# A change to a kernel

A Trainium2 kernel in Tile. Each change is traced through the code before it is run; then its result is given, and at the end why.

## The inputs

From the reference program:

~~~python
D_MODEL = 2048
BATCH = 1
SEQ = 512
DEPTH = 1
CHUNK = 64
N_META = 16
D_RWKV = 1024
RWKV_HEAD = 64
N_RWKV_HEADS = D_RWKV // RWKV_HEAD
D_DECAY_LORA = 64
D_AAA_LORA = 64
D_CONV = 1024
CONV_GROUP = 64
CONV_WIDTH = 3
RMS_EPS = 1e-6
LNX_EPS = 64e-5
RW_COLS = 4 * D_RWKV + D_DECAY_LORA + D_AAA_LORA
CV_COLS = 4 * D_CONV
IN_COLS = RW_COLS + CV_COLS
D_MIX = D_RWKV + D_CONV
kernel_name = "hymba_rwkv7_shortconv_block"
_drawn_inputs = setup_inputs
def setup_inputs(seed: int = 0) -> dict:
    key = jax.random.key(seed)
    ks = jax.random.split(key, 20)
    f32 = jnp.float32
    x = jax.random.normal(ks[0], (BATCH, SEQ, D_MODEL), f32)
    meta_tokens = jax.random.normal(ks[1], (N_META, D_MODEL), f32)
    norm_in_g = 1.0 + 0.05 * jax.random.normal(ks[2], (DEPTH, D_MODEL), f32)
    w_in = jax.random.normal(ks[3], (DEPTH, D_MODEL, IN_COLS), f32) * D_MODEL ** -0.5
    mu_shift = jax.random.uniform(ks[4], (DEPTH, RW_COLS), f32)
    w0 = jax.random.uniform(ks[5], (DEPTH, D_RWKV), f32, minval=-6.0, maxval=1.0)
    w_lora_up = jax.random.normal(ks[6], (DEPTH, D_DECAY_LORA, D_RWKV), f32) * D_DECAY_LORA ** -0.5
    a0 = 0.1 * jax.random.normal(ks[7], (DEPTH, D_RWKV), f32)
    a_lora_up = jax.random.normal(ks[8], (DEPTH, D_AAA_LORA, D_RWKV), f32) * D_AAA_LORA ** -0.5
    k_k = 0.85 + 0.05 * jax.random.normal(ks[9], (DEPTH, D_RWKV), f32)
    k_a = 1.0 + 0.05 * jax.random.normal(ks[10], (DEPTH, D_RWKV), f32)
    r_k = 0.1 * jax.random.normal(ks[11], (DEPTH, N_RWKV_HEADS, RWKV_HEAD), f32)
    lnx_g = 1.0 + 0.05 * jax.random.normal(ks[12], (DEPTH, D_RWKV), f32)
    lnx_b = 0.01 * jax.random.normal(ks[13], (DEPTH, D_RWKV), f32)
    conv_w = jax.random.normal(ks[14], (DEPTH, CONV_WIDTH, D_CONV), f32) * CONV_WIDTH ** -0.5
    w_out = jax.random.normal(ks[15], (DEPTH, D_MIX, D_MODEL), f32) * D_MIX ** -0.5
    norm_f_g = 1.0 + 0.05 * jax.random.normal(ks[16], (D_MODEL,), f32)
    return {"x": x, "meta_tokens": meta_tokens, "norm_in_g": norm_in_g, "w_in": w_in,
            "mu_shift": mu_shift, "w0": w0, "w_lora_up": w_lora_up, "a0": a0,
            "a_lora_up": a_lora_up, "k_k": k_k, "k_a": k_a, "r_k": r_k,
            "lnx_g": lnx_g, "lnx_b": lnx_b, "conv_w": conv_w, "w_out": w_out,
            "norm_f_g": norm_f_g}
def setup_inputs(seed=0):
    import zlib
    import numpy as np
    out = dict(_drawn_inputs(seed))
    spreads = {}
    factors = {'w_lora_up': 3.754,
     'a0': 5.063,
     'k_k': 12.272,
     'k_a': 3.761,
     'lnx_g': 3.981,
     'lnx_b': 28.445}
    for name, (base, spread) in spreads.items():
        noise = np.random.default_rng([zlib.crc32(name.encode()), seed]).standard_normal(out[name].shape)
        drawn = base * np.exp(spread * noise) if base else spread * noise
        out[name] = __import__('jax').numpy.asarray(drawn.astype(out[name].dtype))
    for name, factor in factors.items():
        out[name] = (out[name] * factor).astype(out[name].dtype)
    return out
~~~

## The kernel

This version passes the check below. Parts that the changes do not touch are left out, as marked.

~~~python
from contextlib import ExitStack, nullcontext
import numpy as np
import concourse.bass as bass
import concourse.tile as tile
from concourse import mybir
from concourse._compat import with_exitstack
F32 = mybir.dt.float32
F32R = mybir.dt.float32r
I32 = mybir.dt.int32
AF = mybir.ActivationFunctionType
ALU = mybir.AluOpType
AX = mybir.AxisListType
PSUM = bass.MemoryType.PSUM
DRAM = bass.MemoryType.DRAM
P = 128
DM = 2048
KT = DM // P
SEQ = 512
META = 16
L = SEQ + META
CH = 64
NCH = SEQ // CH + 1
LP = NCH * CH
NPAIR = 8
ALPHA = -0.3032653298563167
RMS_EPS = 1e-6
LNX_EPS = 64e-5
C_ID, C_GM, C_BM, C_HS, C_ON = 0, 128, 384, 512, 514
C_N = 515
V_NG, V_MU, V_W0, V_A0, V_KK, V_KA, V_LG, V_LB, V_RK, V_CW = 0, 16, 49, 57, 65, 73, 81, 89, 97, 105
V_N = 129
BLK = CH * 16 + 16
OPW = 9 * CH
O_AR, O_KK, O_BR, O_X, O_V, O_B, O_K = 0, 128, 256, 320, 384, 448, 512
SCR = NCH * 8 * BLK + 64
FW = dict(
    evac=34, start=1062, lora=2200, gram=8000, gram_b=13500, gram2=5500, misc=2000, v=2000, vt=1000, solve=24500, solve_first=30000,
    tr=3200, lev=3000, cp=4200, out=1500, begin=19500, p=2900, u=2900, s=5200, last=3700, mix=2600,
)
AHEAD, WEIGHTS = 6000, 3000
SLOT, XROW, OUT_AT = 1152, 640, 112
# ... lines 42 to 64 left out
def hymba_kernel(ctx: ExitStack, tc: tile.TileContext, xt, xtok, front, w_in, w_out, pv, lup, cst, msk, gf, out):
    nc = tc.nc
    ctx.enter_context(tc.manual_schedule(engines={mybir.EngineType.PE}))
    cp = ctx.enter_context(tc.tile_pool(name="cp", bufs=1))
    dp = ctx.enter_context(tc.tile_pool(name="dp", bufs=2, space=DRAM))
    wp = ctx.enter_context(tc.tile_pool(name="wp", bufs=3))
    pvt = cp.tile([P, V_N], F32, name="pvt")
    mhalf = cp.tile([P, 8], F32, name="mhalf")
    nc.gpsimd.memset(mhalf, -0.5)
    opd = [dp.tile([NCH * P * OPW], F32, tag=f"opd{j}", name=f"opd{j}", bufs=1) for j in range(NPAIR)]
    rbd = [dp.tile([P, SEQ], F32, tag=f"rbd{j}", name=f"rbd{j}", bufs=1) for j in range(NPAIR)]
    gated = [dp.tile([P, SEQ], F32, tag=f"gated{j}", name=f"gated{j}", bufs=1) for j in range(NPAIR)]
    yd = dp.tile([2 * NPAIR * CH, SEQ], F32, tag="yd", name="yd", bufs=1)
    mixd = {j: dp.tile([P, SEQ], F32, tag=f"mixd{j}", name=f"mixd{j}", bufs=1) for j in range(NPAIR, KT)}
    def col(off, i=0):
        return pvt[:, off + i : off + i + 1]
    def rsqrt(y, v):
        nc.gpsimd.tensor_tensor(out=y, in0=v, in1=mhalf[:, 0 : v.shape[1]], op=ALU.pow)
# ... lines 83 to 94 left out
    N_IN = len(stream)
    def column(j):
        what = plan[j][0]
        return {"B": 0, "gc": 0, "v": 80, "g": 80, "h": 80}.get(what, 16)
# ... lines 99 to 101 left out
    def slot(name, at):
        t = wp.tile([P, SLOT], F32R, tag="w", name=name, bufs=6)
        return t[:, at : at + 512], t[:, at + 512 : at + 1024]
    def slot_of(q):
        if q >= 2 * N_IN:
            return slot(f"w{q}", OUT_AT)
        n = q // 2
        return slot(f"w{q}", column(n % 4 if n < 8 else n // 2))
    def split_w(q, rq, eng):
        hi, lo = slot_of(q)
        nc.scalar.copy(hi, rq)
        low[q] = eng.tensor_tensor(out=lo, in0=rq, in1=hi.bitcast(F32), op=ALU.subtract).ins
        quarters[q] = (hi, lo)
    def prefetch(upto):
        while state["next"] < min(upto, len(stream) if chain else N_IN):
            j = state["next"]
            raw = chain[j - N_IN] if j >= N_IN else wp.tile([P, 1024], F32, tag="raw", name=f"wr{j}", bufs=3)
            state["dma"] = nc.sync.dma_start(raw, stream[j]).ins
            with tc.high_priority(offset=WEIGHTS):
                for q in range(2):
                    split_w(2 * j + q, raw[:, q * 512 : (q + 1) * 512], nc.gpsimd if q and 10 < j < N_IN else nc.vector)
            state["next"] = j + 1
    keep = ctx.enter_context(tc.tile_pool(name="keep", bufs=1, side="right"))
    ph2 = ExitStack()
    cq = ph2.enter_context(tc.tile_pool(name="cq", bufs=1, side="right", reuse_waits="tile"))
    ph1 = ExitStack()
    xp = ph1.enter_context(tc.tile_pool(name="xp", bufs=1))
    xh = xp.tile([P, KT, XROW], F32R, name="xh")
    xl = xp.tile([P, KT, XROW], F32R, name="xl")
    rs = xp.tile([P, L], F32, name="rs")
    la = cq.tile([P, 2, L], F32R, name="la")
    ones = cq.tile([P, P + 2], F32R, name="ones")
    omm = cq.tile([P, 33], F32, name="omm")
    hv = cq.tile([P, 6, 8], F32, name="hv")
    hl = cp.tile([P, 2, 8], F32, name="hl")
    smask = cq.tile([P, NCH, CH], F32, name="smask")
    cs = cq.tile([P, C_N], F32, name="cs")
    ms = cq.tile([P, CH], I32, name="ms")
    ident = cs[:, C_ID : C_ID + P]
    gmask = cs[:, C_GM : C_GM + 256].rearrange("p (h c) -> p h c", h=2)
    pm = ph1.enter_context(tc.tile_pool(name="pm", bufs=4, space=PSUM))
    pz = ph1.enter_context(tc.tile_pool(name="pz", bufs=2, space=PSUM))
    pi = ph1.enter_context(tc.tile_pool(name="pi", bufs=1, space=PSUM))
    scr_x = [dp.tile([SCR], F32, tag=f"sx{b}", name=f"sx{b}", bufs=1) for b in range(2)]
    tp = ph1.enter_context(tc.tile_pool(name="tp", bufs=1))
    def tr(name, dt=F32):
        return cq.tile([P, LP], dt, tag="tr", name=name, bufs=5)
    def tm(name):
        return tp.tile([P, L], F32, tag="tm", name=name, bufs=3)
    warm = tp.tile([P, 1], F32, name="warm")
    nc.gpsimd.memset(warm, 0.0)
    cold = tp.tile([P, 512], F32, tag="tm", name="cold", bufs=3)
    nc.vector.memset(cold, 0.0)
    pwarm = pi.tile([P, 512], F32, tag="ser", name="pwarm")
    for _ in range(2):
        nc.tensor.matmul(pwarm, cold[:, 0:P], cold, start=True, stop=True)
    accd = cq.tile([P, L], F32, tag="k", name="accd")
    raw = {}
    def view(tag, n):
        dims = {
            "v": [P, LP], "vs": [P, NCH, CH], "ar": [P, NCH, 2, CH], "bk": [P, NCH, 3, CH], "g": [P, SEQ],
            "r0": [P, SEQ], "xT0": [P, NCH, CH], "xT1": [P, NCH, CH], "e1": [P, NCH, CH + 1], "bt": [P, 2, NCH - 1, CH],
        }.get(tag, [P, 2, NCH, P])
        t = cq.tile(dims, F32, tag=tag, name=f"in_{tag}")
        return bass.AP(tensor=t.tensor, offset=t.offset, ap=[list(t.ap[0]), [1, n]])
    def load_x(tag, a, n):
        t = view(tag, n * L)
        nc.sync.dma_start(t.rearrange("p (k l) -> p k l", k=n), xt[:, a : a + n, :])
        for k in range(n):
            raw[a + k] = t[:, k * L : (k + 1) * L]
    def split_x(kt, cols=slice(0, L)):
        gain = ng[:, kt : kt + 1]
        nc.scalar.activation(xh[:, kt, cols], raw[kt][:, cols], AF.Copy, scale=gain)
        return nc.vector.scalar_tensor_tensor(
            out=xl[:, kt, cols], in0=raw[kt][:, cols], scalar=gain, in1=xh[:, kt, cols].bitcast(F32),
            op0=ALU.mult, op1=ALU.subtract,
        ).ins
    def square_x(kt, first=False):
        sq = accd if first else tr(f"sqx{kt}")[:, 0:L]
        nc.scalar.activation(sq, raw[kt], AF.Square)
        if not first:
            nc.vector.tensor_tensor(out=accd, in0=accd, in1=sq, op=ALU.add)
    def load_w(n, tag):
        t = view(tag, 512)
        nc.sync.dma_start(t, stream[n][:, 512:1024])
        return t
    def split_piece(n, a, t):
        hi, lo = quarters[2 * n]
        cols = slice(a, a + t.shape[1])
        nc.scalar.copy(hi[:, cols], t)
        nc.vector.tensor_tensor(out=lo[:, cols], in0=t, in1=hi[:, cols].bitcast(F32), op=ALU.subtract)
    for n in range(4):
        quarters[2 * n] = slot_of(2 * n)
    F0, F1, F2 = KT + P + L, 4 * P + L, 8 * P + 2 * L
    fr = [view("bt", F0), view("r0", 3 * P), view("bk", F1), view("gt0", F2)]
    o = 0
    for t in fr:
        nc.sync.dma_start(t, front[:, o : o + t.shape[1]])
        o += t.shape[1]
    ng = fr[0]
    raw[0], raw[1] = fr[0][:, KT + P : F0], fr[2][:, 4 * P : F1]
    for k in range(2):
        raw[2 + k] = fr[3][:, 8 * P + k * L : 8 * P + (k + 1) * L]
    later_w = [load_w(0, "g")]
    load_x("gt1", 4, 4)
    later_w += [load_w(1, "xT1"), load_w(2, "e1"), load_w(3, "xT0")]
    nc.scalar.activation(warm, warm, AF.Tanh)
    load_x("ar", 8, 2)
    load_x("v", 10, 1)
    load_x("vs", 11, 1)
    nc.sync.dma_start(pvt, pv)
    with tc.manual_schedule(engines={mybir.EngineType.DVE, mybir.EngineType.Activation}):
        split_piece(0, 0, fr[0][:, KT : KT + P])
        split_x(0, slice(0, L // 2))
        split_x(0, slice(L // 2, L))
        for n in (1, 2, 3):
            split_piece(n, 0, fr[1][:, (n - 1) * P : n * P])
        split_x(1)
        for n in range(4):
            split_piece(n, P, fr[2][:, n * P : (n + 1) * P])
        for kt in (2, 3):
            split_x(kt)
            if kt == 2:
                for n in range(4):
                    split_piece(n, 2 * P, fr[3][:, 2 * n * P : 2 * (n + 1) * P])
        split_w(1, later_w[0], nc.vector)
        for kt in range(4, 8):
            split_x(kt)
        split_w(3, later_w[1], nc.vector)
        square_x(2, True)
        square_x(3)
        for n in (2, 3):
            split_w(2 * n + 1, later_w[n], nc.vector)
        square_x(0)
        square_x(1)
        head = split_x(8)
    with tc.issue_after(head):
        state["next"] = 4
        prefetch(6)
        for kt in range(9, 12):
            split_x(kt)
            square_x(kt - 5)
        load_x("gt0", 12, 4)
        for kt in range(12, KT):
            split_x(kt)
            square_x(kt - 5)
        for kt in range(KT - 5, KT):
            square_x(kt)
    nc.sync.dma_start(cs, cst)
    nc.sync.dma_start(ms, msk)
    zt = tm("zt")
    nc.gpsimd.memset(zt, 0.0)
    for b in range(2):
        for o, n in ((0, 293), (293, 292)):
            nc.sync.dma_start(scr_x[b][P * o : P * (o + n)].rearrange("(p f) -> p f", p=P), zt[:, 0:n])
    nc.gpsimd.memset(smask, 1.0)
    nc.gpsimd.memset(smask[:, :, 0:1], 0.0)
    with tc.issue_after(head):
        nc.vector.tensor_scalar(
            out=omm, in0=pvt[:, V_MU : V_MU + 33], scalar1=-1.0, scalar2=1.0, op0=ALU.mult, op1=ALU.add
        )
        for d, off in (
            (hv[:, 0], V_W0), (hv[:, 1], V_A0), (hv[:, 2], V_KK), (hv[:, 3], V_KA),
            (hv[:, 5], V_RK), (hl[:, 0], V_LG), (hl[:, 1], V_LB),
        ):
            nc.vector.tensor_scalar(
                out=d, in0=pvt[:, off : off + 8], scalar1=0.5, scalar2=None, op0=ALU.mult
            )
        nc.vector.tensor_scalar(
            out=hv[:, 4], in0=pvt[:, V_KA : V_KA + 8], scalar1=-0.5, scalar2=1.0, op0=ALU.mult, op1=ALU.add
        )
    nc.scalar.copy(ones, cs[:, C_BM : C_BM + P + 2])
    HALF = SEQ // 2
    FULL = ((0, HALF), (HALF, L))
    TAIL = ((0, HALF), (HALF, SEQ + 2))
    REAL = ((0, SEQ),)
    PLACED = ((0, SEQ, META), (SEQ, SEQ + 2, META - 2), (SEQ + 2, L, 0))
    def steps(ps, ranges, k4, q, ks=range(4), rs_=range(2)):
        hi, lo = quarters[q]
        for r, (a, b) in enumerate(ranges):
            if r not in rs_:
                continue
            for k in ks:
                kt = 4 * k4 + k
                w = slice(k * P, (k + 1) * P)
                for n, (ww, xx) in enumerate(((hi, xh), (hi, xl), (lo, xh))):
                    nc.tensor.matmul(
                        ps[r], ww[:, w], xx[:, kt, a:b], start=(kt == 0 and n == 0), stop=(kt == KT - 1 and n == 2)
                    )
                    yield (b - a) * 0.43
    def banks(ranges, name, pool, tag):
        return [pool.tile([P, b - a], F32, tag=tag, name=f"ps_{name}_{r}") for r, (a, b) in enumerate(ranges)]
    def main(j, ranges, name):
        prefetch(2 * j + 4)
        ps = banks(ranges, name, pm, "main")
        for k4 in range(4):
            if k4 == 1:
                prefetch(2 * j + 5)
            for r in (1, 0) if name[0] == "k" else range(len(ranges)):
                yield from steps(ps, ranges, k4, 4 * j + k4, rs_=(r,))
        return ps
    def scaled(ranges, ps, dst, base):
        for (a, b), p in zip(ranges, ps):
            for c, d, t in PLACED:
                c0, d0 = max(a, c), min(b, d)
                if c0 < d0:
                    o = t + c0 - c - base
                    nc.vector.tensor_tensor(
                        out=dst[:, o : o + d0 - c0], in0=p[:, c0 - a : d0 - a], in1=rs[:, c0:d0], op=ALU.mult
                    )
    def shift_full(ps, m, name, dst):
        pr = cq.tile([P, L + 1], F32, tag="pr", name=f"pr_{name}", bufs=2)
        nc.gpsimd.memset(pr[:, 0:1], 0.0)
        scaled(FULL, ps, pr, -1)
        sh = tm(f"sh_{name}")[:, 0:L]
        nc.scalar.activation(sh, pr[:, 0:L], AF.Copy, scale=col(V_MU, m))
        for (a, b), d in dst:
            nc.vector.scalar_tensor_tensor(
                out=d, in0=pr[:, a + 1 : b + 1], scalar=omm[:, m : m + 1], in1=sh[:, a:b], op0=ALU.mult, op1=ALU.add
            )
    def shift_real(ps, m, name, dst):
        pr = cq.tile([P, L + 1], F32, tag="pr", name=f"pr_{name}", bufs=2)
        scaled(TAIL, ps, pr, 14)
        sh = tm(f"sh_{name}")[:, 0:SEQ]
        nc.scalar.activation(sh, pr[:, 1 : SEQ + 1], AF.Copy, scale=col(V_MU, m))
        nc.vector.scalar_tensor_tensor(
            out=dst, in0=pr[:, 2 : SEQ + 2], scalar=omm[:, m : m + 1], in1=sh, op0=ALU.mult, op1=ALU.add
        )
    def padded(t):
        return (((0, META), t[:, 0:META]), ((META, L), t[:, CH:LP]))
    def gate(g, name):
        th = tm(f"th_{name}")[:, 0:SEQ]
        nc.scalar.activation(th, g, AF.Tanh, scale=0.5)
        nc.vector.scalar_tensor_tensor(out=g, in0=th, scalar=1.0, in1=g, op0=ALU.add, op1=ALU.mult)
    def use_lora(ps):
        pre = tm("lora_pre")[:, 0:L]
        shift_full(ps, 32, "lora", (((0, L), pre),))
        th = tr("lora_th")[0:64, 0:L]
        al = tr("lora_al")[0:64, 0:L]
        nc.scalar.activation(th, pre[0:64], AF.Tanh)
        nc.vector.tensor_copy(al, pre[64:128])
        for j, t in enumerate((th, al)):
            nc.scalar.copy(la[0:64, j], t)
            nc.vector.tensor_tensor(out=la[64:128, j], in0=t, in1=la[0:64, j].bitcast(F32), op=ALU.subtract)
    got = {}
    def behind_of(what):
        return tc.issue_after(state.pop(what)) if what in state else nullcontext()
    def use(what, i, ps):
        if what == "lora":
            use_lora(ps)
        elif what in ("k", "v"):
            t = cq.tile([P, LP], F32, tag=what, name=f"{what}{i}")
            nc.gpsimd.memset(t[:, META:CH], 0.0)
            shift_full(ps, tile_of[what] + i, f"{what}{i}", padded(t))
            got[what, i] = t
        elif what in ("r", "g"):
            t = cq.tile([P, SEQ], F32, tag=f"r{i % 2}" if what == "r" else "g", name=f"{what}{i}")
            shift_real(ps, tile_of[what] + i, f"{what}{i}", t)
            if what == "g":
                gate(t, f"r{i}")
                later(14000, lambda: nc.sync.dma_start(gated[i], t))
            got[what, i] = t
        elif what == "C":
            u = tm(f"u{i}")
            scaled(TAIL, ps, u, 14)
            got[what, i] = u
        elif what == "h":
            u = got["C", i]
            hh = tm(f"hh{i}")
            with behind_of("turned"):
                scaled(TAIL, ps, hh, 14)
            n = SEQ + 2
            nc.gpsimd.tensor_tensor(out=u[:, 0:n], in0=u[:, 0:n], in1=hh[:, 0:n], op=ALU.mult)
            cv = tp.tile([P, SEQ], F32, tag="cw", name=f"cv{i}")
            nc.scalar.activation(cv, u[:, 0:SEQ], AF.Copy, scale=col(V_CW, i))
            for j in (1, 2):
                nc.vector.scalar_tensor_tensor(
                    out=cv, in0=u[:, j : j + SEQ], scalar=col(V_CW, 8 * j + i), in1=cv, op0=ALU.mult, op1=ALU.add
                )
            got[what, i] = cv
            if i == 0:
                nc.gpsimd.tensor_tensor(out=cv, in0=cv, in1=got["B", 0], op=ALU.mult)
        elif what == "B":
            b = tm(f"b{i}")[:, 0:SEQ] if i else cq.tile([P, SEQ], F32, name="b0")
            with behind_of("split"):
                scaled(REAL, ps, b, META)
            got[what, i] = b
            if i:
                nc.gpsimd.tensor_tensor(out=got["h", i], in0=got["h", i], in1=b, op=ALU.mult)
        else:
            cv = got["h", i]
            g = tm(f"gc{i}")[:, 0:SEQ]
            with behind_of("split"):
                scaled(REAL, ps, g, META)
            gate(g, f"c{i}")
            o = direct.get(8 + i, cv)
            nc.vector.scalar_tensor_tensor(out=o, in0=cv, scalar=0.5, in1=g, op0=ALU.mult, op1=ALU.mult)
            if o is cv:
                later(9000, lambda: nc.sync.dma_start(mixd[8 + i], cv))
        ready.add((what, i))
    ready = set()
    direct = {}
    def token_scale_sums():
        pss = pi.tile([P, 8], F32, tag="misc", name="pss")
        for j, (a, b) in enumerate(((0, 128), (128, 256), (256, 384), (384, 512), (512, L))):
            nc.tensor.matmul(pss[0 : b - a, j : j + 1], accd[:, a:b], cs[:, C_ON : C_ON + 1], start=True, stop=True)
        var = tp.tile([P, 3, 8], F32, tag="nv", name="var0")
        nc.gpsimd.memset(var[:, 0], 1.0)
# ... lines 410 to 413 left out
        yb = cq.tile([P, 5, P], F32, tag="gt0", name="yb")
        for a, b in ((0, 4), (4, 5)):
            rsqrt(var[:, 1, a:b], var[:, 0, a:b])
            nc.gpsimd.tensor_copy(yb[:, a:b], var[:, 1, a:b].unsqueeze(2).to_broadcast([P, b - a, P]))
        return yb
    def token_scale(yb, part):
        prs = pi.tile([P, 512], F32, tag="misc", name="prs")
        if part == 0:
            for j in range(4):
                nc.tensor.transpose(prs[:, j * P : (j + 1) * P], yb[:, j], ident)
            nc.vector.tensor_copy(rs[:, 0:512], prs)
        else:
            nc.tensor.transpose(prs[:, 0:META], yb[0:META, 4], ident[0:META, 0:META])
            nc.vector.tensor_copy(rs[:, 512:L], prs[:, 0:META])
    def mains():
        pa = banks(FULL, "lora", pm, "main")
        pb = banks(FULL, "k0", pz, "tz")
        pc = banks(TAIL, "r0", pm, "main")
        pd = [pi.tile([P, SEQ], F32, tag="ser", name="ps_B0")]
        four = ((pa, FULL), (pb, FULL), (pc, TAIL), (pd, REAL))
# ... lines 434 to 461 left out
        use("B", 0, pd)
        for j in range(4, len(plan)):
            what, i = plan[j]
            rg = FULL if what in ("k", "v") else REAL if what in ("B", "gc") else TAIL
            ps = yield from main(j, rg, f"{what}{i}")
            if what == "B" and i < 4 or (what, i) == ("gc", 0):
                state["split"] = low[4 * j + 4]
# ... lines 469 to 472 left out
    def later(ns, fn):
        pending.append((clock[0] + ns, fn))
        pending.sort(key=lambda e: e[0])
    def run_pending(upto):
        while pending and pending[0][0] <= upto:
            fn = pending.pop(0)[1]
            with tc.issue_after(state["dma"]):
                fn()
    def step():
        t = next(flow, None)
        if t is None:
            run_pending(float("inf"))
        else:
            clock[0] += t
            run_pending(clock[0])
        return t
    def fill(ns):
        while ns > 0:
            seen = len(ready)
            t = step()
            if t is None:
                return
            ns -= t
            if len(ready) > seen:
                ns += FW["evac"]
    def until(*key):
        while key not in ready:
            step()
    def low_rank(i, j, up, w0, name, pad):
# ... lines 502 to 504 left out
        for a, b in ((0, 272), (272, L)):
            z = pz.tile([P, b - a], F32, tag="tz", name=f"{name}_{a}")
            nc.tensor.matmul(z, hi[:, j], la[:, j, a:b], start=True, stop=False)
            nc.tensor.matmul(z, lo[:, j], la[:, j, a:b], start=False, stop=True)
            with tc.high_priority(offset=AHEAD):
                if a == 0:
                    nc.scalar.activation(t[:, 0:META], z[:, 0:META], AF.Tanh, bias=w0, scale=0.5)
                    nc.scalar.activation(t[:, CH : 5 * CH], z[:, META:272], AF.Tanh, bias=w0, scale=0.5)
                else:
                    nc.scalar.activation(t[:, 5 * CH : LP], z, AF.Tanh, bias=w0, scale=0.5)
            fill(FW["lora"])
        return t
    def ahead():
        return tc.high_priority(offset=AHEAD)
    def c3(t):
        return t.rearrange("p (c s) -> p c s", s=CH)
    def lora_up(i):
        raw = cq.tile([P, 2, P], F32, tag="lur", name=f"lur{i}")
        hi = cq.tile([P, 2, P], F32R, tag="luh", name=f"luh{i}")
        lo = cq.tile([P, 2, P], F32R, tag="lul", name=f"lul{i}")
        nc.sync.dma_start(raw, lup[i])
        nc.scalar.copy(hi, raw)
        nc.vector.tensor_tensor(out=lo, in0=raw, in1=hi.bitcast(F32), op=ALU.subtract)
        return hi, lo
    def split(t, name, n):
        hi = tr(f"{name}_h", F32R)[:, 0:n]
        lo = tr(f"{name}_l", F32R)[:, 0:n]
        nc.scalar.copy(hi, t)
        nc.vector.tensor_tensor(out=lo, in0=t, in1=hi.bitcast(F32), op=ALU.subtract)
        return hi, lo
    heads = [(h, slice(64 * h, 64 * h + 64), slice(64 - 64 * h, 128 - 64 * h)) for h in range(2)]
    place = [(i % 2) * 4 + i // 2 for i in range(NPAIR)]
    dd = keep.tile([P, NCH, NPAIR], F32, name="dd")
    def spot(i, row, rows_n, c0, cn, step, o, n):
        d = opd[i]
        return bass.AP(
            tensor=d.tensor, offset=d.offset + (c0 * P + row) * OPW + o, ap=[[OPW, rows_n], [step * P * OPW, cn], [1, n]]
        )
    def stash(i, src, o, n, row=0, rows_n=P, c0=0, cn=NCH, step=1):
        nc.sync.dma_start(spot(i, row, rows_n, c0, cn, step, o, n), src)
    def behind(dst, src):
        with tc.issue_after(state["dma"]):
            nc.sync.dma_start(dst, src)
    def stash_later(ns, *a):
        later(ns, lambda: stash(*a))
    def prepare(i):
        p = i % 2
        until("k", i)
        k = got["k", i]
        ar = cq.tile([P, NCH, 2, CH], F32, tag="ar", name=f"ar{i}")
        bk = cq.tile([P, NCH, 3, CH], F32, tag="bk", name=f"bk{i}")
        e1 = cq.tile([P, NCH, CH + 1], F32, tag="e1", name=f"e1{i}")
        up = lora_up(i)
        fill(FW["start"] if i else 6700)
        tz = low_rank(i, 0, up, hv[:, 0, i : i + 1], f"tz{i}", -1.0)
        ta = low_rank(i, 1, up, hv[:, 1, i : i + 1], f"ta{i}", 0.0)
        nc.gpsimd.tensor_scalar(out=tz, in0=tz, scalar1=1.0, scalar2=None, op0=ALU.add)
        cc = tr(f"cc{i}")
        nc.vector.tensor_tensor_scan(cc, smask.rearrange("p c s -> p (c s)"), tz, 0.0, op0=ALU.mult, op1=ALU.add)
        nc.gpsimd.memset(e1[:, :, 0:1], 1.0)
        nc.scalar.activation(e1[:, :, 1 : CH + 1], c3(cc), AF.Exp, scale=ALPHA)
        e2 = tr(f"e2{i}")
        nc.scalar.activation(e2, cc, AF.Exp, scale=-ALPHA)
        te = tr(f"te{i}")
        nc.vector.scalar_tensor_tensor(out=te, in0=ta, scalar=1.0, in1=e2, op0=ALU.add, op1=ALU.mult)
        nc.vector.scalar_tensor_tensor(
            out=bk[:, :, 0], in0=c3(k), scalar=hv[:, 2, i : i + 1], in1=c3(te), op0=ALU.mult, op1=ALU.mult
        )
        nc.scalar.copy(bk[64:128, :, 2], bk[64:128, :, 0])
        nc.gpsimd.tensor_scalar(
            out=ta, in0=ta, scalar1=hv[:, 3, i : i + 1], scalar2=hv[:, 4, i : i + 1], op0=ALU.mult, op1=ALU.add
        )
        nc.vector.scalar_tensor_tensor(
            out=ar[:, :, 0], in0=c3(k), scalar=col(V_KK, i), in1=e1[:, :, 0:CH], op0=ALU.mult, op1=ALU.mult
        )
        nc.vector.tensor_tensor(out=ta, in0=ta, in1=k, op=ALU.mult)
        nc.vector.tensor_tensor(out=bk[:, :, 1], in0=c3(ta), in1=c3(e2), op=ALU.mult)
        nc.gpsimd.tensor_copy(dd[:, :, place[i]], e1[:, :, CH])
        nc.gpsimd.memset(ar[:, 0, 1], 0.0)
        until("r", i)
        r = got["r", i]
        nc.vector.tensor_tensor(
            out=ar[:, 1:NCH, 1], in0=c3(r), in1=e1[:, 1:NCH, 1 : CH + 1], op=ALU.mult
        )
        nc.vector.scalar_tensor_tensor(
            out=r, in0=r, scalar=hv[:, 5, i : i + 1], in1=ta[:, CH:LP], op0=ALU.mult, op1=ALU.mult
        )
        sq = tr(f"sq{i}")
        nc.scalar.activation(sq, k, AF.Square, scale=col(V_KK, i))
        sqh, sql = split(sq, f"sq{i}", LP)
        rh, rl = split(r, f"rk{i}", SEQ)
        fill(FW["gram_b" if p else "gram"])
        gt = cq.tile([P, 2, NCH, P], F32, tag=f"gt{p}", name=f"gt{i}")
        def gram(z, c, c0):
            for h, hs, ho in heads:
                nc.tensor.matmul(
                    z[h][:, c - c0],
                    bk[hs, c, h : h + 2, :].rearrange("p a s -> p (a s)"),
                    ar[hs, c].rearrange("p a s -> p (a s)"),
                    start=True, stop=True,
                )
        def masked(z, c0, c1):
            with ahead():
                for h in range(2):
                    nc.vector.tensor_tensor(
                        out=gt[:, h, c0:c1],
                        in0=z[h],
                        in1=gmask[:, h].unsqueeze(1).to_broadcast([P, c1 - c0, P]),
                        op=ALU.mult,
                    )
        za = [pz.tile([P, 4, P], F32, tag="tz", name=f"g{i}_0_{h}") for h in range(2)]
        zc = [pi.tile([P, 4, P], F32, tag=("misc", "ser")[h], name=f"g{i}_4_{h}") for h in range(2)]
        for c in range(8):
            gram(za if c < 4 else zc, c, c // 4 * 4)
        masked(za, 0, 4)
        masked(zc, 4, 8)
        fill(FW["gram2"])
        ze = [pz.tile([P, P + 288 * (1 - h)], F32, tag="tz", name=f"g{i}_8_{h}") for h in range(2)]
        gram([z[:, 0:P].unsqueeze(1) for z in ze], 8, 8)
        n2 = tr(f"n2{i}")
        zn = pi.tile([2, 288], F32, tag="misc", name=f"n2_{i}")
        zs = ((zn, 0, 288), (ze[0][0:2, P : P + 288], 288, LP))
        for z, a, b in zs:
            nc.tensor.matmul(z, ones[:, P : P + 2], sqh[:, a:b], start=True, stop=False)
            nc.tensor.matmul(z, ones[:, P : P + 2], sql[:, a:b], start=False, stop=True)
        zb = pi.tile([P, SEQ], F32, tag="ser", name=f"zb{i}")
        nc.tensor.matmul(zb, ones[:, 0:P], rh, start=True, stop=False)
        nc.tensor.matmul(zb, ones[:, 0:P], rl, start=False, stop=True)
        with ahead():
            for z, a, b in zs:
                nc.scalar.copy(n2[0:2, a:b], z)
            masked([z[:, 0:P].unsqueeze(1) for z in ze], 8, 9)
        nc.scalar.copy(r, zb)
        fill(FW["misc"])
        bt = cq.tile([P, NCH - 1, 2, CH // 2, 2], F32, tag="bt", name=f"bt{i}")
        for a in range(2):
            nc.vector.transpose(bt[:, :, :, :, a], bk[:, 0 : NCH - 1, a].rearrange("p c (t s) -> p c t s", t=2))
        sg = dp.tile([SCR], F32, tag="sg", name=f"sg{i}")
        sn = dp.tile([2 * LP], F32, tag="sn", name=f"sn{i}")
        sx = scr_x[i % 2]
        def rows(t, h):
            return bass.AP(tensor=t.tensor, offset=t.offset + h * 4 * BLK, ap=[[CH, CH], [8 * BLK, NCH], [1, CH]])
        def blocks(t):
            return bass.AP(tensor=t.tensor, offset=t.offset, ap=[[BLK, 8 * NCH], [CH, 16], [1, 16]])
        behind(
            bass.AP(tensor=sn.tensor, offset=sn.offset, ap=[[CH, 2], [P, NCH], [1, CH]]), c3(n2[0:2])
        )
        for h in range(2):
            behind(rows(sg, h), gt[64 * h : 64 * h + 64, h, :, 0:CH])
        NB = 8 * NCH
        d = cq.tile([NB, 256], F32, tag="d", name=f"d{i}").rearrange("p (s t) -> p s t", t=16)
        stash_later(1500, i, ar.rearrange("p c a s -> p c (a s)"), O_AR, 2 * CH)
        for h, hs, ho in heads:
            stash_later(5500 + 1000 * h, i, gt[ho, h], O_KK, 2 * CH, 64 * h, 64)
            stash_later(7500 + 1000 * h, i, gt[hs, h, :, CH:P], O_BR, CH, 64 * h, 64)
        nd = cq.tile([NB, 16], F32, tag="nd", name=f"nd{i}")
        behind(d, blocks(sg))
        behind(nd, sn.rearrange("(p s) -> p s", s=16))
        y = cq.tile([NB, 256], F32, tag="y", name=f"y{i}").rearrange("p (s t) -> p s t", t=16)
        nc.gpsimd.memset(y, 0.0)
        nc.vector.tensor_scalar(out=nd, in0=nd, scalar1=1e-24, scalar2=None, op0=ALU.max)
        nc.vector.reciprocal(nd, nd)
        yf = y.rearrange("p s t -> p (s t)")
        df = d.rearrange("p s t -> p (s t)")
        prod = tr(f"prod{i}")[0:NB, 0:512]
        tt = cq.tile([NB, 64], F32, tag="tt", name=f"tt{i}")
        nc.vector.tensor_copy(yf[:, 0:256:17], nd)
        nc.vector.tensor_tensor(out=tt[:, 0:8], in0=df[:, 1:256:34], in1=nd[:, 0:16:2], op=ALU.mult)
        nc.vector.tensor_tensor(out=yf[:, 1:256:34], in0=tt[:, 0:8], in1=nd[:, 1:16:2], op=ALU.mult)
        def sub(x, r0, c0, dims):
            return bass.AP(tensor=x.tensor, offset=x.offset + r0 * 16 + c0, ap=[list(x.ap[0])] + dims)
        for m in (2, 4, 8):
            for b in range(16 // (2 * m)):
                o = b * 2 * m
                pq = prod[:, : m * m * m].rearrange("p (i j k) -> p i j k", i=m, j=m)
                tq = tt[:, : m * m]
                nc.vector.tensor_tensor(
                    out=pq,
                    in0=sub(d, o, o + m, [[16, m], [0, m], [1, m]]),
                    in1=sub(y, o + m, o + m, [[0, m], [1, m], [16, m]]),
                    op=ALU.mult,
                )
                nc.vector.tensor_reduce(
                    out=tq.rearrange("p (i j) -> p i j", i=m), in_=pq, op=ALU.add, axis=AX.X
                )
                nc.vector.tensor_tensor(
                    out=pq,
                    in0=sub(y, o, o, [[16, m], [0, m], [1, m]]),
                    in1=bass.AP(tensor=tq.tensor, offset=tq.offset, ap=[list(tq.ap[0]), [0, m], [1, m], [m, m]]),
                    op=ALU.mult,
                )
                nc.vector.tensor_reduce(out=sub(y, o, o + m, [[16, m], [1, m]]), in_=pq, op=ALU.add, axis=AX.X)
        xT = cq.tile([P, NCH, CH], F32, tag=f"xT{p}", name=f"xT{i}")
        xo = cq.tile([P, 4, CH], F32, tag=f"xo{p}", name=f"xo{i}")
        def load_inverse():
            for h in range(2):
                nc.sync.dma_start(xT[64 * h : 64 * h + 64], rows(sx, h))
                nc.sync.dma_start(
                    xo[64 - 64 * h : 128 - 64 * h],
                    bass.AP(
                        tensor=sx.tensor, offset=sx.offset + (8 + 4 * h) * BLK,
                        ap=[[CH, CH], [16 * BLK, 4], [1, CH]],
                    ),
                )
        later((22500 if i == 1 else 20500) if p else 29000, lambda: nc.sync.dma_start(blocks(sx), y))
        later((24500 if i == 1 else 22500) if p else 33000, load_inverse)
        for h, hs, ho in heads:
            for b in range(2):
                for t in range(2):
                    stash_later(
                        9000 + 900 * (4 * h + 2 * b + t), i, bt[64 * h + 32 * b : 64 * h + 32 * b + 32, :, t].rearrange("p c s a -> p c (s a)"),
                        O_B + 64 * b, 64, 64 * h + 32 * t, 32, 0, NCH - 1,
                    )
        until("v", i)
        v = got["v", i]
        nc.vector.tensor_tensor(out=r, in0=r, in1=v[:, CH:LP], op=ALU.mult)
        later(12500, lambda: nc.sync.dma_start(rbd[i], r))
        fill(FW["v"])
        vs = cq.tile([P, NCH, CH], F32, tag="vs", name=f"vs{i}")
        nc.vector.transpose(vs.rearrange("p c s -> p (c s)"), v)
        for b in range(4):
            for t in range(2):
                stash_later(
                    14000 + 1000 * (2 * b + t), i, vs[32 * b : 32 * b + 32, :, 32 * t : 32 * t + 32], O_V + 32 * (b % 2), 32,
                    64 * (1 - b // 2) + 32 * t, 32,
                )
        fill(FW["vt"])
        return dict(gt=gt, xT=xT, xo=xo, i=i)
    def invert(two):
        first = two[0]["i"]
        both = range(2)
        fill(FW["solve"] + 2400 * (first == 2) if first else FW["solve_first"])
        run_pending(float("inf"))
        def wide(name):
            return tr(name)[:, 0 : 8 * CH].rearrange("p (q k s) -> p q k s", q=2, s=CH)
        xn = [tr(f"xn{t['i']}") for t in two]
        with ahead():
            for q in both:
                state["turned"] = nc.vector.transpose(
                    xn[q][:, CH:LP], two[q]["xT"][:, 1:NCH].rearrange("p c s -> p (c s)")
                ).ins
        fill(FW["tr"])
        z = [pz.tile([P, 2, 4, CH], F32, tag="tz", name=f"t{first}_{e}") for e in range(2)]
# ... lines 748 to 760 left out
        z = [pz.tile([P, 2, 4, CH], F32, tag="tz", name=f"z{first}_{e}") for e in range(2)]
# ... lines 762 to 771 left out
        with ahead():
            for q in both:
                xT, xo = two[q]["xT"], two[q]["xo"]
                for e in range(2):
                    nc.vector.copy_predicated(
                        xT[:, 2 - e : NCH : 2], ms.unsqueeze(1).to_broadcast([P, 4, CH]), z[e][:, q]
                    )
                nc.vector.transpose(xn[q][:, CH:LP], xT[:, 1:NCH].rearrange("p c s -> p (c s)"))
            for q in both:
                xT, xo = two[q]["xT"], two[q]["xo"]
# ... lines 782 to 785 left out
        z = [pz.tile([P, 2, 4, 32], F32, tag="tz", name=f"t2{first}_{e}") for e in range(2)]
# ... lines 787 to 800 left out
        z = [pz.tile([P, 2, 4, 32], F32, tag="tz", name=f"z2{first}_{e}") for e in range(2)]
# ... lines 802 to 816 left out
        def put_inverse():
            for t in two:
                if t["i"] % 2 == 0:
                    stash(t["i"], t["xT"], O_X, CH)
                else:
                    for h, hs, ho in heads:
                        stash(t["i"], t["xT"][hs], O_X, CH, 64 - 64 * h, 64)
        later(5500, put_inverse)
        fill(FW["out"] if first < NPAIR - 2 else FW["begin"])
    def load_chunk(ch, c, pairs, ops):
        n = OPW if c < NCH - 1 else O_B
        for i in pairs:
            t = ch.tile([P, OPW], F32, tag=f"ct{i}", name=f"ct{i}_{c}", bufs=2)
            nc.sync.dma_start(t[:, 0:n], spot(i, 0, P, c, 1, 1, 0, n))
            ops[c, i] = t
    def recur(ch):
# ... lines 833 to 836 left out
        for c in range(NCH):
            last = c == NCH - 1
            z = [pz.tile([P, 2, 4, CH], F32, tag="tz", name=f"rz{c}_{e}") for e in range(2)]
# ... lines 840 to 850 left out
            pn = ch.tile([P, 2, 4, CH], F32, tag="pn", name=f"pn{c}", bufs=2)
# ... lines 852 to 863 left out
            u = ch.tile([P, 2, 4, CH], F32, tag="u", name=f"u{c}", bufs=2)
# ... lines 865 to 869 left out
            if not last:
                zs = pi.tile([P, NPAIR, CH], F32, tag="misc", name=f"zs{c}")
            if c:
                zy = pi.tile([P, NPAIR - 1, CH], F32, tag="ser", name=f"zy{c}")
            for k in range(4):
                for e in range(2):
                    t, j = ops[c, 2 * k + e], 4 * e + k
                    if not last:
                        bb = t[:, O_B : O_B + 2 * CH].rearrange("p (s a) -> p a s", a=2)
                        here += [(zs, j, bb[:, 0], 0, u[:, e, k], 0, 2), (zs, j, bb[:, 1], 0, t[:, O_V : O_V + CH], 1, 2)]
                    if c and j < NPAIR - 1:
                        there += [
# ... lines 882 to 885 left out
                    elif c:
# ... lines 887 to 890 left out
                        ]
            for n in range(max(len(here), len(there))):
                if n < len(here):
                    d, j, t, o, x, a, b = here[n]
                    for h, hs, ho in heads:
                        w = t[hs, o : o + CH] if o else t[hs]
                        nc.tensor.matmul(d[hs, j], w, x[hs], start=(a == 0), stop=(a == b - 1))
                if n < len(there):
                    d, j, x, o, t, a, b = there[n]
                    for h, hs, ho in heads:
# ... lines 901 to 903 left out
            if not last:
                new = ch.tile([P, NPAIR, CH], F32, tag="st", name=f"st{c}", bufs=2)
                scale = dd[:, c].unsqueeze(2).to_broadcast([P, NPAIR, CH])
                with ahead():
                    if c:
                        nc.vector.tensor_tensor(out=new, in0=zs, in1=st, op=ALU.add)
                    nc.vector.tensor_tensor(out=new, in0=new if c else zs, in1=scale, op=ALU.mult)
                st = new
            if c:
                norm(ch, (zy, z[0][:, 0, 0:1]), c)
            fill(FW["s"])
    def norm(ch, zs, c):
        nv = ch.tile([P, 4, NPAIR], F32, tag="nv", name=f"nv{c}", bufs=2)
        yc = ch.tile([P, NPAIR, CH], F32, tag="yc", name=f"yc{c}", bufs=2)
        yt = ch.tile([P, NPAIR * CH], F32, tag="yt", name=f"yt{c}", bufs=2)
        def spread(j):
            return nv[:, j].unsqueeze(2).to_broadcast([P, NPAIR, CH])
        for z, j in zip(zs, (slice(0, NPAIR - 1), slice(NPAIR - 1, NPAIR))):
            nc.vector.tensor_reduce(out=nv[:, 0, j], in_=z, op=ALU.add, axis=AX.X)
            nc.vector.scalar_tensor_tensor(
# ... lines 924 to 934 left out
        def put():
            for b in range(4):
                nc.sync.dma_start(
                    bass.AP(
                        tensor=yd.tensor,
                        offset=yd.offset + (b // 2) * NPAIR * CH * SEQ + (c - 1) * CH + 32 * (b % 2),
                        ap=[[SEQ, 32], [32 * SEQ, 2 * NPAIR], [1, 32]],
                    ),
                    yt[32 * b : 32 * b + 32].rearrange("p (t s) -> p t s", s=32),
                )
# ... lines 945 to 950 left out
    with tc.tile_pool(name="ch", bufs=1, side="right", reuse_waits="tile") as ch:
        recur(ch)
    pp = ctx.enter_context(tc.tile_pool(name="pp", bufs=1, side="right", reuse_waits="tile"))
    mix = [pp.tile([P, 4, SEQ], F32, tag=f"R{m}", name=f"mix{m}") for m in range(4)]
# ... lines 955 to 958 left out
    gp = pt.enter_context(tc.tile_pool(name="gp", bufs=1, side="right", reuse_waits="tile"))
    parts = {}
    HT = SEQ // 2
    T0, T1 = slice(0, HT), slice(HT, SEQ)
    def split_mix(j):
        n = HT if j < NPAIR else SEQ
        parts[j] = [pp.tile([P, n], F32R, name=f"m{a}{j}") for a in range(2)]
        mh, ml = parts[j]
        raw = mix[j // 4][:, j % 4]
        if j < NPAIR:
            rb = gp.tile([P, SEQ], F32, tag="rb", name=f"rb{j}", bufs=3)
            gg = gp.tile([P, SEQ], F32, tag="gg", name=f"gg{j}", bufs=3)
# ... lines 971 to 984 left out
    def quarter(k, tk, q):
        return mix[2 * k + q][:, :, tk]
    def sums(q):
        a11, a21, a12, a22 = quarter(0, T0, q), quarter(0, T1, q), quarter(1, T0, q), quarter(1, T1, q)
        nc.vector.tensor_tensor(out=a22, in0=a22, in1=a21, op=ALU.subtract)
        nc.vector.tensor_tensor(out=a21, in0=a11, in1=a21, op=ALU.subtract)
        nc.vector.scalar_tensor_tensor(out=a11, in0=a22, scalar=-1.0, in1=a11, op0=ALU.mult, op1=ALU.subtract)
        nc.vector.scalar_tensor_tensor(out=a12, in0=a11, scalar=-1.0, in1=a12, op0=ALU.mult, op1=ALU.subtract)
# ... lines 993 to 1001 left out
    px = ctx.enter_context(tc.tile_pool(name="px", bufs=1, side="right", reuse_waits="tile"))
    def new_chain(half, g):
        return (px if g < 3 else pw).tile([P, 1024], F32, tag=f"X{g}", name=f"x{half}{g}")
# ... lines 1005 to 1010 left out
    for _ in flow:
        pass
    prefetch(len(stream))
    ph1.close()
    pw = ctx.enter_context(tc.tile_pool(name="pw", bufs=1, reuse_waits="tile"))
    po = ctx.enter_context(tc.tile_pool(name="po", bufs=8, space=PSUM, reuse_waits="tile"))
    ssq = pw.tile([P, 92], F32, name="ssq")[:, 0:20].rearrange("p (a b) -> p a b", b=5)
    fv = pw.tile([P, 4, 3], F32, name="fv")
    sform = {
        (f, q): [pw.tile([P, 4, HT], F32R, tag=f"{f}{q}{a}", name=f"{f}{q}{a}") for a in range(2)]
        for q in range(2) for f in forms
    }
    xa = [pw.tile([P, 1024], F32, name=f"xa{t}") for t in range(4)]
    def split_form(f, q):
        k, tk = forms[f]
        x = mix[k + q][:, :, tk]
        hi, lo = sform[f, q]
        nc.scalar.copy(hi, x)
        nc.vector.tensor_tensor(out=lo, in0=x, in1=hi.bitcast(F32), op=ALU.subtract)
    LEFT = {"M1": 0, "M2": T0, "M7": "S3", "Q6": "S5", "P5": "S1", "P4": T1, "M3": "S4"}
# ... lines 1031 to 1036 left out
    U = {unit: u for u, unit in enumerate(units)}
    right, straight = {}, {}
    def left(prod, jj, part, s):
        w = LEFT[prod]
        tk = slice(s * P, (s + 1) * P)
        if isinstance(w, str):
            return sform[w, jj // 4][part][:, jj % 4, tk]
        if w == 0:
            return parts[jj][part][:, tk]
        return parts[NPAIR + jj][part][:, w][:, tk]
    def rows_of(half, k, col, g):
        return w_out[2 * half + col, 4 * k + g]
    def begin_chain(half, g):
        if half or g == 3:
            chain[g] = new_chain(half, g)
        nc.sync.dma_start(chain[g], rows_of(half, 0, 0, g))
    def request(half, k, col, g):
        t = wp.tile([P, 1024], F32, tag="raw", name=f"wo{half}{k}{col}{g}", bufs=3)
        state["dma"] = nc.sync.dma_start(t, rows_of(half, k, col, g)).ins
        straight[half, k, col, g] = t
    def add_by_transfer(half, k, col, g):
        nc.gpsimd.dma_start(chain[g], rows_of(half, k, col, g), accum_op=ALU.add)
    def add(t, *block):
        x, y = straight[block], t()
        nc.vector.tensor_tensor(out=y, in0=y, in1=x, op=ALU.add)
    def split_unit(unit, t, home=None):
        for q in range(2):
            rq = t()[:, q * 512 : (q + 1) * 512]
            if home is None:
                hi, lo = slot(f"o{U[unit]}_{q}", OUT_AT)
            else:
                hi, lo = home[q]
            nc.scalar.copy(hi, rq)
            nc.vector.tensor_tensor(out=lo, in0=rq, in1=hi.bitcast(F32), op=ALU.subtract)
            right[unit, q] = (hi, lo)
    def here(t, n):
        return xa[t][:, n * 512 : (n + 1) * 512] if n < 2 else xb[n - 2][:, t]
    def onto(t, n, ps, op):
        h = here(t, n)
        nc.vector.tensor_tensor(out=h, in0=h, in1=ps, op=op)
    def squares(t, n, part=None):
        o = slice(0, 512) if part is None else slice(256 * part, 256 * part + 256)
        sq = pw.tile([P, 512], F32, tag="sqj", name=f"sqj{n}_{t}_{part}")
        j = (0, 1, 3, 2)[n] + (part or 0)
        nc.scalar.activation(sq[:, o], here(t, n)[:, o], AF.Square, scale=DM**-0.5, accum_out=ssq[:, t, j : j + 1])
    def gain(t, n, eng, o=slice(0, 512)):
        h = here(t, n)[:, o]
        eng.tensor_tensor(out=h, in0=h, in1=gfb[:, n * 512 : (n + 1) * 512][:, o], op=ALU.mult)
    def product(unit, bank, s_):
        half, prod, g = unit
        for s in s_:
            for q in range(2):
                jj = 2 * g + q
                hi, lo = right[unit, q]
                for n, (m, w) in enumerate(((0, hi), (0, lo), (1, hi))):
                    nc.tensor.matmul(
                        bank[s], left(prod, jj, m, s), w, start=(jj == 0 and n == 0), stop=(jj == 7 and n == 2)
                    )
    shared = []
    def close(half, prod, z):
        n = 2 * half
        if prod == "M1":
            shared[:] = [pw.tile([P, 512], F32, tag=f"sh{s}", name=f"sh{half}{s}") for s in range(2)]
# ... lines 1100 to 1125 left out
    def at(u, fn, *args):
        calls.setdefault(max(u, -1), []).append((fn, args))
    def load_xa(t):
        behind(xa[t], xtok[t * P : (t + 1) * P, 0:1024])
    xb, gfs = [], []
    def load_xb(m):
        xb.append(pp.tile([P, 4, 512], F32, tag=f"R{2 + m}", name=f"xb{m}"))
        c = 1024 + 512 * m
        behind(xb[m], xtok[:, c : c + 512].rearrange("(t p) c -> p t c", p=P))
    def load_gain():
        gfs.append(pp.tile([P, 4, 512], F32, tag="R0", name="gfb").rearrange("p a b -> p (a b)"))
        behind(gfs[0], gf.partition_broadcast(P))
    def gain(t, n, eng, o=slice(0, 512)):
        h = here(t, n)[:, o]
        eng.tensor_tensor(out=h, in0=h, in1=gfs[0][:, n * 512 : (n + 1) * 512][:, o], op=ALU.mult)
    def load_home(g):
        request(1, 1, 0, g)
        f = ("S1", "S3", "S4", "S5")[g]
        tiles = [
            pw.tile([P, 4, HT], F32R, tag=f"{f}0{a}", name=f"home{g}{a}").rearrange("p a b -> p (a b)") for a in range(2)
        ]
        split_unit(
            (1, "M2", g), passing(1, 1, 0, g),
            [(tiles[0][:, 512 * q : 512 * q + 512], tiles[1][:, 512 * q : 512 * q + 512]) for q in range(2)],
        )
    def passing(*block):
        return lambda: straight[block]
    def chained(g):
        return lambda: chain[g]
# ... lines 1155 to 1197 left out
    LATE = {"M1": 2, "M7": 2, "M3": 2, "Q6": 3}
    z = {}
    for u, unit in enumerate(units):
# ... lines 1201 to 1205 left out
        if g == 0:
            z[prod] = [po.tile([P, 512], F32, tag="o", name=f"{prod}{half}{s}") for s in range(2)]
# ... lines 1208 to 1214 left out
    def row_part(t, n):
        w = fv[:, t, 0:1]
        nc.vector.tensor_reduce(out=w, in_=ssq[:, t, 0:n], op=ALU.add, axis=AX.X)
        nc.vector.tensor_scalar(out=w, in0=w, scalar1=RMS_EPS, scalar2=None, op0=ALU.add)
    scales = {}
    def row_scale(t, n, eng=nc.gpsimd):
        f = fv[:, t]
        w, v, r = f[:, 0:1], f[:, 1:2], f[:, 2:3]
        eng.tensor_scalar(out=v, in0=ssq[:, t, n : n + 1], scalar1=w, scalar2=None, op0=ALU.add)
        rsqrt(r, v)
        scales[t] = r
    def finish(t, ns):
        r = scales[t]
        o = out[t * P : (t + 1) * P]
        for n in ns:
            if n:
                x, a, b = here(t, n), 512 * n, 512 * n + 512
                nc.vector.scalar_tensor_tensor(out=x, in0=x, scalar=r, in1=gfb[:, a:b], op0=ALU.mult, op1=ALU.mult)
            else:
                x, a, b = xa[t], 0, 1024
                nc.scalar.activation(x, x, AF.Copy, scale=r)
            nc.sync.dma_start(o[:, a:b], x)
    def finish_last(t):
        r = scales[t]
        o = out[t * P : (t + 1) * P]
        nc.vector.tensor_scalar(out=here(t, 2), in0=here(t, 2), scalar1=r, scalar2=1.0, op0=ALU.mult, op1=ALU.mult)
        nc.sync.dma_start(o[:, 1024:1536], here(t, 2))
        nc.scalar.activation(here(t, 0), here(t, 0), AF.Copy, scale=r)
        nc.scalar.dma_start(o[:, 0:512], here(t, 0))
        nc.gpsimd.tensor_scalar(out=here(t, 3), in0=here(t, 3), scalar1=r, scalar2=1.0, op0=ALU.mult, op1=ALU.mult)
        nc.vector.tensor_scalar(out=here(t, 1), in0=here(t, 1), scalar1=r, scalar2=1.0, op0=ALU.mult, op1=ALU.mult)
        nc.sync.dma_start(o[:, 512:1024], here(t, 1))
        nc.scalar.dma_start(o[:, 1536:DM], here(t, 3))
    with tc.manual_schedule(engines={mybir.EngineType.DVE, mybir.EngineType.Activation, mybir.EngineType.Pool}):
        end = po.tile([P, 512], F32, tag="o", name="end")
# ... lines 1250 to 1263 left out
        ends = [po.tile([P, 256], F32, tag="o", name=f"end{part}") for part in range(2)]
# ... lines 1265 to 1293 left out
    def cols(a):
        return np.asarray(a).reshape(-1, P).T
    def swapped(a, first, last):
        a = np.array(cols(a))
        a[:, first:last] = np.roll(a[:, first:last], CH, 0)
        return a
# ... lines 1300 to 1318 left out
def kernel(**inputs):
# ... lines 1320 to 1323 left out
    for name, a in _layout(inputs).items():
        a = np.ascontiguousarray(a)
        arrays[f"in_{name}_dram"] = a
        args.append(
            nc.dram_tensor(f"in_{name}_dram", a.shape, mybir.dt.from_np(a.dtype), kind="ExternalInput").ap()
        )
    args.append(nc.dram_tensor("out_0_dram", (SEQ, DM), F32, kind="ExternalOutput").ap())
# ... lines 1331 to 1335 left out
~~~

## The check

Each version is built for the chip and then run in the instruction-level simulator with its race detector on. The run must end, and the outputs must be finite and agree with the reference within bounds. A version can fail by a data race, a semaphore race, a deadlock, NaN or inf, wrong values, a read of memory that it has not written, or a refusal by the build. The simulator fills memory that was never written with NaN and refuses most reads of bytes that still belong to an earlier tile. Tile gives a tile its slot at its first write; tiles of one tag take their slots in the order in which the code first writes them, while other ready work may be reordered; a deadlock over slots is found when the kernel is built.

## Change 1, to the kernel above

~~~diff
--- before.py
+++ after.py
@@ -297,7 +297,7 @@
         for k4 in range(4):
             if k4 == 1:
                 prefetch(2 * j + 5)
-            for r in (1, 0) if name[0] == "k" else range(len(ranges)):
+            for r in range(len(ranges)):
                 yield from steps(ps, ranges, k4, 4 * j + k4, rs_=(r,))
         return ps
     def scaled(ranges, ps, dst, base):
@@ -614,16 +614,16 @@
                     )
         za = [pz.tile([P, 4, P], F32, tag="tz", name=f"g{i}_0_{h}") for h in range(2)]
         zc = [pi.tile([P, 4, P], F32, tag=("misc", "ser")[h], name=f"g{i}_4_{h}") for h in range(2)]
-        for c in range(8):
-            gram(za if c < 4 else zc, c, c // 4 * 4)
+        ze = [pm.tile([P, 1, P], F32, tag="main", name=f"g{i}_8_{h}") for h in range(2)]
+        for c in range(NCH):
+            gram((za, zc, ze)[c // 4], c, c // 4 * 4)
         masked(za, 0, 4)
         masked(zc, 4, 8)
+        masked(ze, 8, 9)
         fill(FW["gram2"])
-        ze = [pz.tile([P, P + 288 * (1 - h)], F32, tag="tz", name=f"g{i}_8_{h}") for h in range(2)]
-        gram([z[:, 0:P].unsqueeze(1) for z in ze], 8, 8)
         n2 = tr(f"n2{i}")
-        zn = pi.tile([2, 288], F32, tag="misc", name=f"n2_{i}")
-        zs = ((zn, 0, 288), (ze[0][0:2, P : P + 288], 288, LP))
+        zn = [pool.tile([2, 288], F32, tag=t, name=f"n2_{i}_{t}") for pool, t in ((pi, "misc"), (pz, "tz"))]
+        zs = ((zn[0], 0, 288), (zn[1], 288, LP))
         for z, a, b in zs:
             nc.tensor.matmul(z, ones[:, P : P + 2], sqh[:, a:b], start=True, stop=False)
             nc.tensor.matmul(z, ones[:, P : P + 2], sql[:, a:b], start=False, stop=True)
@@ -633,7 +633,6 @@
         with ahead():
             for z, a, b in zs:
                 nc.scalar.copy(n2[0:2, a:b], z)
-            masked([z[:, 0:P].unsqueeze(1) for z in ze], 8, 9)
         nc.scalar.copy(r, zb)
         fill(FW["misc"])
         bt = cq.tile([P, NCH - 1, 2, CH // 2, 2], F32, tag="bt", name=f"bt{i}")
~~~

### Trace

1. The hunks, in order.
- Hunk 1: `main` issues the ranges of a `k` projection in order (0, 1) instead of (1, 0). Touches pool `pm`, tag `main`, 4 slots.
- Hunk 2a: `ze` becomes two `[P, 1, P]` tiles in `pm`, tag `main`; `gram` for chunk 8 and `masked(ze, 8, 9)` move ahead of `fill(FW["gram2"])`.
- Hunk 2b: `zn` becomes two `[2, 288]` tiles, in `pi`/`misc` and `pz`/`tz`.
- Hunk 3: the late `masked` call for chunk 8 is removed.

2. Hunk 1. Do the `start` and `stop` flags still fit? `start=(kt == 0 and n == 0)` and `stop=(kt == KT - 1 and n == 2)` are per `ps[r]`, and `ps[0]`, `ps[1]` are separate tiles in separate banks. Each range still begins at kt = 0 and ends at kt = 15. Only the order of first writes changes, so `ps[0]` (256 columns) takes its slot before `ps[1]` (272 columns). Values are unaffected.

3. Indices of hunk 2a. c = 0: `za`, c0 = 0, index 0. c = 5: `zc`, c0 = 4, index 1. c = 8: `ze`, c0 = 8, `z[h][:, 0]` of shape `[P, P]`. `bk[hs, 8, h : h + 2]` and `ar[hs, 8]` are the operands the old call read, and their writers stand above the block. `masked(ze, 8, 9)` multiplies `[P, 1, P]` by a mask broadcast to `[P, 1, P]`, with one PSUM input on VectorE. Shapes agree, and `gt[:, h, 8:9]` is written before `behind(rows(sg, h), ...)` reads it.

4. Row tiles. The Trainium skill, "PSUM — Partial Sum Buffer", says two TensorE writes from different row tiles must not meet in one bank. h = 0 uses rows 0 to 63, h = 1 rows 64 to 127, and each writes its own tile `ze[h]`, each padded to a bank. For c = 8 the neighbours on TensorE are c = 7 (into `zc`, pool `pi`) and the stream's next matmul. No bank is shared between row tiles.

5. Space. `main` is sized to its largest tile and padded to one bank; `ze[h]` needs 512 bytes per partition. `zn[1]` needs 288 × 4 = 1152 bytes, under 2 KiB. Banks stay at 4 (`pm`) + 2 (`pz`) + 2 (`pi`: `misc`, `ser`) = 8.

6. Hunk 2b. `zn[0]` takes `misc` after `zc[0]`, whose reader `masked(zc, 4, 8)` precedes it. `zn[1]` takes a `tz` slot after `za[0]`, `za[1]`, both read by `masked(za, 0, 4)`. Each is written with `start=True` and read by `nc.scalar.copy(n2[0:2, a:b], z)`. These slots free without help from later TensorE work.

7. Hunk 3. The removed call carried the wait of VectorE on the chunk 8 matmuls. The same call now stands earlier, and the dependency moves with it. Nothing else hung on it.

8. Slots of `main`: is there room for two more tiles at the point where `ze` is written? TensorE runs in traced order: `tc.manual_schedule(engines={mybir.EngineType.PE})`. `prepare` is interleaved with the projection stream through `fill`, which calls `step()`, and `steps` yields after every single matmul. So `fill(FW["gram_b" if p else "gram"])`, just ahead of the block, stops at an arbitrary matmul inside some projection j. That projection holds its banks: two for FULL or TAIL, one for REAL. Its readers are in `use(...)`, which is traced only after its last matmul, and that matmul lies behind the `gram` matmuls in TensorE's order.

9. Two readings of the slot rule. If a tag's slots went round in order of first write, tile number n would need tile n − 4 released. If any free slot may be taken, at most 4 tiles may be live. Both are run below.

10. One trip by hand. Let tiles a0, a1 belong to the finished projection j − 1 and b0, b1 to the running projection j, both already written.
- `ze[0]` is the next tile. Four back is a0. Its readers in `scaled` were traced earlier and need only finished matmuls. It frees.
- `ze[1]`: four back is a1, which frees the same way. Live: b0, b1, `ze[0]`, `ze[1]` = 4.
- `masked(ze, 8, 9)` reads both right away; it needs only the chunk 8 matmuls and `gt`.
- Projection j finishes in `fill(FW["gram2"])` or later. Projection j + 1 wants c0, c1. In rotation they follow b0, b1 and stall until `scaled` has read them; from a free pool they take the slots of `ze`. Either way VectorE's reads depend only on earlier TensorE work.
No cycle.

11. The awkward stop: `fill` ends after b0's first write, before b1's. The order of first writes is a0, a1, b0, `ze[0]`, `ze[1]`, b1. Four back from `ze[0]` is the tile before a0, finished. Four back from `ze[1]` is a0; from b1, a1. The next tile c0 follows b0, complete by then. Live count peaks at 4 only if `masked` has not yet run. If slots instead followed the order of `tile()` calls, the order a0, a1, b0, b1, `ze[0]`, `ze[1]` gives step 10 again. With a REAL projection running, one bank is held and there is a slot to spare.

12. Can a finished projection's readers be held back by something later? `h`, `B` and `gc` read under `behind_of("turned")` and `behind_of("split")`. These refer to instructions traced before the `use` call: the `transpose` in `invert`, and `low[4 * j + 4]`, a weight split. Those need a DMA, a `tr` slot or a `w` slot, each released by work traced ahead of the `use` call. `scaled` also needs `pr` or `tm` slots, released by ScalarE, VectorE and GpSimd work traced before. None of this waits on the `gram` matmuls of the current pair. The delay stalls TensorE at `ze`, but it ends.

13. First and last trips. For i = 0, `until("k", 0)` and `until("r", 0)` have passed. `pa` and `pc` hold all four `main` slots at the start; `low_rank` reads `la`, which `use_lora` writes after reading `pa`, and `r0` is ready only after `shift_real` has read `pc`. Both pairs are therefore released by earlier work. Lines 434 to 461 of `mains` and the plan are left out. For i = 7 the stream is still running, since `recur` keeps filling, so step 10 applies unchanged.

14. Accumulation bits. `gram` uses `start=True` and clears the bits of its whole bank. That bank belongs to `ze[h]` alone, so the open groups in b0 and b1 keep their bits. A later projection tile in that bank begins with its own `start=True`.

15. Weighing. Shapes, operands and space hold. The only candidate fault is a slot deadlock on `main`, and the count gives at most 2 held by an unfinished projection plus 2 for `ze`, equal to `bufs=4`, with every other holder released by earlier work. The riskiest new access is the write of `ze[1]` into the fourth `main` slot in the middle of a projection; it is closed by `pm = ... bufs=4` together with `masked(ze, 8, 9)` standing directly behind the `gram` loop. The version is expected to pass.

Verdict before the run: it passes the check (chance of passing: 85 in 100).

### Result

The version passed the check. It also gave the right result on a Trainium2 chip.

## Why change 1 passed

A near version failed with a data race:

~~~text
PsumBankConflict: PSUM bank conflict (core 0): PE WRITE(g0_8_1114) and the earlier PE WRITE(g0_8_1114) both use PSUM bank 3, partitions 0-31, and nothing orders them: the earlier instruction is PE instruction #574 and engine PE is only synchronized with PE instructions through #476. PSUM collision: two Tensor Engine matmuls from different row tiles (stationary operands at SBUF partitions 0 and 64, tiling mode 64x128) write the same PSUM bank quadrant (partitions 0-127 and 0-127) without ordering. The PE array runs different row tiles of one tiling mode concurrently; on trn2 this is NRT error 1004 (PSUM_COLLISION) at 4 or more fp32 columns per matmul and silently wrong sums at 1-2 columns.
[cut]
~~~

From that version to this one:

~~~diff
--- before.py
+++ after.py
@@ -615,6 +615,5 @@
         za = [pz.tile([P, 4, P], F32, tag="tz", name=f"g{i}_0_{h}") for h in range(2)]
         zc = [pi.tile([P, 4, P], F32, tag=("misc", "ser")[h], name=f"g{i}_4_{h}") for h in range(2)]
-        ze = pm.tile([P, 2, P], F32, tag="main", name=f"g{i}_8")
-        ze = [ze[:, h : h + 1] for h in range(2)]
+        ze = [pm.tile([P, 1, P], F32, tag="main", name=f"g{i}_8_{h}") for h in range(2)]
         for c in range(NCH):
             gram((za, zc, ze)[c // 4], c, c // 4 * 4)
~~~

The place most open to a fault was the new home of the chunk 8 Gram products. `gram` issues two matmuls back to back, `for h, hs, ho in heads`. Their stationary operands `bk[hs, c, h : h + 2, :]` start at SBUF partitions 0 and 64, so they are different row tiles, and both outputs span partitions 0 to 127.

The deciding rule stands in the Trainium skill, "PSUM — Partial Sum Buffer", and in the message alike: two row tiles of one tiling mode may not write one bank and quadrant without ordering.

The near version put both heads in one tile, `pm.tile([P, 2, P], F32, tag="main", ...)`, 2 × 128 × 4 = 1024 bytes in a single bank. The message names exactly that pair: two PE writes to `g0_8_1114` in bank 3, operands at partitions 0 and 64, the earlier one #574 while PE was synchronized only through #476.

This version gives each head a tile of its own: `ze = [pm.tile([P, 1, P], F32, tag="main", ...) for h in range(2)]`, hence two banks. The starting kernel was protected the same way, by one `pz.tile` per `h`.

The price is a second `main` slot. A running projection holds at most 2, `ze` takes 2, `bufs=4` covers both, and `masked(ze, 8, 9)` frees them without waiting for later TensorE work.

The trace in hindsight. The row-tile check in step 4 decided it: each head writes its own `ze[h]` in its own bank, the very line whose absence the near version's message reports. Steps 8 to 11 closed the slot count, 2 + 2 = 4. Step 15 ranked that slot risk first; the near run shows the shared bank was a risk of the same line. Two wordings are inexact: step 15 puts `masked(ze, 8, 9)` directly behind the `gram` loop, where `masked(za, 0, 4)` and `masked(zc, 4, 8)` stand between, and step 2 says only the first writes change order, where the two ranges swap in every `k4`. Step 13 rested on left-out lines of `mains` and the plan, its i = 7 case on `fill` calls in `recur`; step 12 argued the `w` and `tr` releases without running them. The successful build settles the slot doubt whichever reading in step 9 holds.

To carry over. When the outputs of matmuls of one tiling mode whose stationary operands start at different partitions (0 and 64), and whose outputs cover the same PSUM quadrants, are moved to another PSUM pool, check that each row tile still has a tile, and so a bank, of its own, or that the writes are ordered. Then count those tiles plus the ones an unfinished accumulation holds against the tag's `bufs`.
